# A change to a kernel

A Trainium2 kernel in Tile. Each change is traced through the code before it is run; then its result is given, and at the end why.

## The inputs

From the reference program:

~~~python
D_MODEL = 1024
BATCH = 1
SEQ = 512
DEPTH = 2
CHUNK = 64
PE_DIM = 256
EPS = 1e-6
M_HEADS = 4
M_DK = 256
M_DV = 256
M_QK = M_HEADS * M_DK
M_V = M_HEADS * M_DV
CONV_K = 4
R_HEADS = 4
R_DK = 256
R_DV = 512
R_QK = R_HEADS * R_DK
R_V = R_HEADS * R_DV
ROPE_BASE = 10000.0
D_FF = 4 * D_MODEL
IN_SIZES = (M_QK, M_QK, M_V, M_V, M_HEADS, M_HEADS, R_QK, R_QK, R_V, R_V, D_MODEL, D_MODEL)
N_IN = M_QK * 2 + M_V * 2 + M_HEADS * 2 + R_QK * 2 + R_V * 2 + D_MODEL * 2
F_GATE_OFFSET = M_QK * 2 + M_V * 2 + M_HEADS
kernel_name = "hybrid_mlstm_retention_griffin_block"
_drawn_inputs = setup_inputs
def setup_inputs(seed: int = 0) -> dict:
    key = jax.random.key(seed)
    ks = jax.random.split(key, 24)
    f32 = jnp.float32
    def nrm(k, shape, scale):
        return jax.random.normal(k, shape, f32) * scale
    def gain(k, shape):
        return 1.0 + 0.05 * jax.random.normal(k, shape, f32)
    b_in = nrm(ks[4], (DEPTH, N_IN), 0.02)
    f_bias = jnp.linspace(3.0, 6.0, M_HEADS, dtype=f32)[None, :] + nrm(ks[5], (DEPTH, M_HEADS), 0.1)
    b_in = b_in.at[:, F_GATE_OFFSET:F_GATE_OFFSET + M_HEADS].set(f_bias)
    return {
        "x": nrm(ks[0], (BATCH, SEQ, D_MODEL), 1.0),
        "p": nrm(ks[1], (DEPTH, BATCH, SEQ, PE_DIM), 1.0),
        "norm1_g": gain(ks[2], (DEPTH, D_MODEL)),
        "w_in": nrm(ks[3], (DEPTH, D_MODEL, N_IN), D_MODEL ** -0.5),
        "b_in": b_in,
        "conv_w": nrm(ks[6], (DEPTH, CONV_K, 2 * M_QK), CONV_K ** -0.5),
        "conv_b": nrm(ks[7], (DEPTH, 2 * M_QK), 0.02),
        "m_norm_g": gain(ks[8], (DEPTH, M_V)),
        "r_norm_g": gain(ks[9], (DEPTH, R_V)),
        "w_bm": nrm(ks[10], (DEPTH, M_V, D_MODEL), M_V ** -0.5),
        "w_br": nrm(ks[11], (DEPTH, R_V, D_MODEL), R_V ** -0.5),
        "w_out": nrm(ks[12], (DEPTH, D_MODEL, D_MODEL), D_MODEL ** -0.5),
        "norm2_g": gain(ks[13], (DEPTH, D_MODEL)),
        "w_ff1": nrm(ks[14], (DEPTH, D_MODEL, D_FF), D_MODEL ** -0.5),
        "b_ff1": nrm(ks[15], (DEPTH, D_FF), 0.02),
        "w_ff2": nrm(ks[16], (DEPTH, D_FF, D_MODEL), D_FF ** -0.5),
        "b_ff2": nrm(ks[17], (DEPTH, D_MODEL), 0.02),
        "norm3_g": gain(ks[18], (DEPTH, D_MODEL)),
        "w_pe_gate": nrm(ks[19], (DEPTH, D_MODEL, D_MODEL), D_MODEL ** -0.5),
        "w_pe": nrm(ks[20], (DEPTH, PE_DIM, D_MODEL), PE_DIM ** -0.5),
        "final_g": gain(ks[21], (D_MODEL,)),
    }
def setup_inputs(seed=0):
    import zlib
    import numpy as np
    out = dict(_drawn_inputs(seed))
    spreads = {}
    factors = {'conv_b': 8.0, 'm_norm_g': 3.27, 'r_norm_g': 2.972, 'b_ff2': 3.229, 'norm3_g': 7.145}
    for name, (base, spread) in spreads.items():
        noise = np.random.default_rng([zlib.crc32(name.encode()), seed]).standard_normal(out[name].shape)
        drawn = base * np.exp(spread * noise) if base else spread * noise
        out[name] = __import__('jax').numpy.asarray(drawn.astype(out[name].dtype))
    for name, factor in factors.items():
        out[name] = (out[name] * factor).astype(out[name].dtype)
    return out
~~~

## The kernel

This version passes the check below. Parts that the changes do not touch are left out, as marked.

~~~python
from contextlib import ExitStack
import numpy as np
import concourse.bass as bass
import concourse.tile as tile
from concourse import mybir
F32 = mybir.dt.float32
F32R = mybir.dt.float32r
AF = mybir.ActivationFunctionType
OP = mybir.AluOpType
SYNC = mybir.DependencyInfo(mybir.DependencyClass.Sync, mybir.DependencyReason.DATA)
ORDER = mybir.DependencyInfo(mybir.DependencyClass.NoSync, mybir.DependencyReason.DATA)
P = 128
T = 512
NT = T // P
D = 1024
KT = D // P
L = 2
H = 4
EPS = 1e-6
Q = 512
S = 256
UN = 1024
LOOK = 2
WARM = 20
NTMP = 6
RAWS = 4
PIECES = 3
PAD = 48
LAST = 4
SIGN = (1.0, -1.0)
CQ, CK, CV, CO, CI, CF = 0, 1024, 2048, 3072, 4096, 4100
CRQ, CRK, CRV, CRG, CGM, CGR = 4104, 5128, 6152, 8200, 10248, 11272
_B = {}
# ... lines 34 to 39 left out
NB = _nb
def ff_order():
    seq = [("f", 0, p) for p in range(4)]
    for b in range(3):
        seq.append(("f", b + 1, 0))
        seq += [("o", b, p) for p in range(4)]
        seq += [("f", b + 1, p) for p in range(1, 4)]
    return seq, [("o", 3, p) for p in range(4)]
PRODUCTS = {"P1": ("A", 0, 0), "P5": ("A", 1, 4), "P2": ("B", 0, 2), "P6": ("B", 1, 5), "P3": ("C", 0, 6),
            "P7": ("C", 1, 3), "P4": ("D", 0, 1)}
PIECE = {"A": ("B11", "t1"), "C": ("B22", "t3"), "B": ("B21",), "D": ()}
GIVEN = ("B11", "B12", "B21", "B22")
MADE = {"t1": ("B12", "B11"), "t3": ("B12", "B22"), "t2": ("t1", "B22"), "t4": ("t2", "B21")}
WIDE = {"P1": ("B11", 0), "P5": ("t1", 4), "P6": ("t2", 5), "P2": ("B21", 2), "P7": ("t3", 3), "P3": ("B22", 6),
        "P4": ("t4", 1)}
TURNS = [(x, u) for x in ("P1", "P5") for u in range(2)] + [(x, u) for u in range(2) for x in ("P6", "P2")]
TURNS += [(x, u) for x in ("P7", "P3", "P4") for u in range(2)]
HALVES = [(WIDE[x][0], u) for x, u in TURNS]
STEP, SHARE = 4.5, 0.7
TIME = {"PAIR": (9.9, 3.9), "WIDE": (5.45, 2.7)}
def parts_of(u):
    return {"PAIR": list(PIECE), "WIDE": HALVES}.get(u[0], [0])
READY = {"P1": 2, "P4": 2, "P5": 3, "P2": 4, "P6": 4, "P3": 4, "P7": 5}
def is_wide(g):
    return g[1][:2] == "rv"
def MADE_OF(g):
    return ("t1", "t3", "t2") if is_wide(g) else ("t1", "t3")
# ... lines 67 to 69 left out
        def rqk(h):
            return [("w_in", 0, c + k * 256) for k in (h, h + 1) for c in (CRQ, CRK)]
        def rg(h):
            return [("w_in", 0, CRG + h * 512 + 256 * p) for p in range(4)]
# ... lines 74 to 84 left out
def unit_list(i):
    u = [("IF",)]
    def t8(w, col, row=0):
        u.append(("T8", w, row, col))
    def v(col):
        for k in range(4):
            u.append(("V", k, col))
    def pair(g, p):
        u.append(("PAIR", (i, g), p))
    def mqk(h):
        for d in range(2):
            t8("w_in", CQ + h * 256 + d * P)
        for d in range(2):
            t8("w_in", CK + h * 256 + d * P)
    def mo(h):
        for d in range(2):
            t8("w_in", CO + h * 256 + d * P)
    def rqk(h):
        for a in range(2):
            pair(f"rqk{h // 2 * 2}", h % 2 * 2 + a)
    def rg(h):
        for a in range(2):
            pair(f"rg{h // 2 * 2}", h % 2 * 2 + a)
    def full(w, col=0, row=0, lo=0, hi=8):
        for c in range(lo, hi):
            t8(w, col + c * P, row)
# ... lines 111 to 122 left out
    mo(3)
    u.append(("WIDE", (i, "rv0"), 0))
    full("w_bm", 0, 0, 0, 4)
    rqk(0)
# ... lines 127 to 130 left out
    rg(0)
    u.append(("WIDE", (i, "rv2"), 0))
    rqk(2)
    rg(1)
# ... lines 135 to 141 left out
    full("w_out")
    def pairs(seq):
        for kind, b, p in seq:
            if kind == "f":
                t8("w_ff1", b * 1024 + 256 * p)
                t8("w_ff1", b * 1024 + 256 * p + P)
            else:
                pair(f"ff{b}", p)
    pairs(ff_order()[0])
    u.append(("PE", 0))
    u.append(("PE", 1))
    pairs(ff_order()[1])
    full("w_pe_gate")
    return u
def build(ctx, tc, ins, out):
    nc = tc.nc
    ve, ac, gp, te = nc.vector, nc.scalar, nc.gpsimd, nc.tensor
    units = [u for i in range(L) for u in unit_list(i)]
    NU = len(units)
    def pool(name, bufs, **kw):
        return ctx.enter_context(tc.tile_pool(name=name, bufs=bufs, **kw))
    def phase(name, side, bufs=1):
        return tc.alloc_tile_pool(name=name, bufs=bufs, side=side, reuse_waits="tile")
# ... lines 165 to 167 left out
    padp.tile([P, PAD], F32, name="pad")
    wpool = pool("w", PIECES)
    bpool = pool("big", 1)
    opool = pool("one", 1)
    psum = pool("ps", 8, space=bass.MemoryType.PSUM)
    cur = {}
    def shift(pl, side, start):
        if (side == "left") == start:
            pl.tile([P, 16 if start else 48], F32, name="shift", tag="shift")
# ... lines 177 to 179 left out
    bm_dram = tc.dram_tile([L, KT, P, T], F32, name="bm_spill")
    rv_dram = tc.dram_tile([L, 2, NT, P, T], F32, name="rv_spill")
    bc = cpool.tile([P, L, NB], F32, name="bc")
    nc.scalar.dma_start(bc[:, 0, :], ins["vecs"][0])
    ident = cpool.tile([P, P], F32, name="ident")
    ones_r = cpool.tile([P, P], F32R, name="ones_r")
    ones = ones_r.bitcast(F32)
    gp.memset(ones, 1.0)
    nhalf = cpool.tile([P, NT], F32, name="nhalf")
    gp.memset(nhalf, -0.5)
    def ps(name):
        return psum.tile([P, T], F32, name=name, tag="ps")
    def tmp(name, dt=F32):
        return cur["tmp"].tile([P, T], dt, name=name, tag="t", bufs=cur["ntmp"])
    def split(src, hi_ap, lo_ap):
        a = ac.activation(hi_ap, src, AF.Copy)
        return a, ve.tensor_sub(lo_ap, src, hi_ap.bitcast(F32))
    def in_order(kind, *new):
        for a, b in zip(cur.get(kind, ()), new):
            tc.add_manual_dep(b.ins, a.ins.name, ORDER, reason="order of the weights")
        cur[kind] = new
    index, given, sums = {}, {}, {}
    at = {"unit": 0, "credit": -12.0, "prep": 0, "load": 0, "whole": 0, "step": 0, "wpairs": 0, "wwide": 0}
    for g, v in groups().items():
        index[g] = len(index)
# ... lines 205 to 211 left out
    def block(g, x):
        return given[g, x] if x in GIVEN else sums[g, x]
    def flat(a):
        return a.rearrange("a p q -> (a p q)").rearrange("(r w) -> r w", r=P)
    def sum_steps():
        out = []
        for g in index:
            out += [(g, "t1", 0), (g, "t3", 0), (g, "t1", 1), (g, "t3", 1)]
            if is_wide(g):
                out += [(g, "t2", 0), (g, "t2", 1)]
        return out
    steps = sum_steps()
    made = {g: 0 for g in index}
    def step():
        g, x, a = steps[at["step"]]
        at["step"] += 1
        made[g] += 1
        kw = {"accum_op": OP.add} if a else {}
        dma = gp.dma_start(flat(block(g, x)), flat(block(g, MADE[x][a])), max_dma_last_dim=4096, **kw)
        tc.add_manual_dep(dma.ins, cur["mm"].ins.name, SYNC, reason="pace of the sums")
    def tick(kind=None):
        t, load = TIME.get(kind, (5.45, 1.5))
        at["credit"] += SHARE * t - load
        while at["step"] < len(steps) and at["credit"] >= 0:
            at["credit"] -= STEP * len(groups()[steps[at["step"]][0]]) / 4 if not is_wide(steps[at["step"]][0]) else STEP
            step()
    def next_unit():
        n = at["unit"]
        at["unit"] += 1
        tick(units[n][0])
        return n
    order = [(n, x) for n, u in enumerate(units) for x in parts_of(u)]
    place = {x: k for k, x in enumerate(order)}
    loads = [(n, x) for n, x in order if x != "D" and x not in (("t4", 0), ("t4", 1))]
    raws, pieces, kept = {}, {}, {}
    formed = {}
    room = unit_list(0).index(("T8", "w_out", 0, 0))
    cur["room"], cur["more"] = (), None
    def fill_raws(most=RAWS + 1):
        while at["load"] < len(loads) and len(raws) + len(kept) < most:
            n, x = loads[at["load"]]
            r = None
            if n in cur["room"] and cur["more"] not in raws:
                cur["more"] = n, x
                r = cur["low"].tile([P, UN], F32, name=f"wr{at['load']}", tag="wrx", bufs=1)
            elif len(raws) - (cur["more"] in raws) >= RAWS:
                break
            raws[n, x] = r = r or wpool.tile([P, UN], F32, name=f"wr{at['load']}", tag="wr", bufs=RAWS)
            if x:
                _, g, p = units[n]
                assert made[g] == 2 * len(MADE_OF(g)), (g, made[g], at["unit"])
                if is_wide(g):
                    in_order("load", nc.sync.dma_start(r, block(g, x[0])[x[1]]))
                else:
                    for k, y in enumerate(PIECE[x]):
                        in_order("load", nc.sync.dma_start(r[:, k * Q:(k + 1) * Q], block(g, y)[p]))
            else:
                in_order("load", nc.sync.dma_start(r, ins["wstream"][at["whole"]]))
                at["whole"] += 1
            at["load"] += 1
    def prep_next():
        n, x = order[at["prep"]]
        at["prep"] += 1
        fill_raws()
        w = Q if x == "D" else UN
        pl = cur["last"] if n >= NU - LAST else wpool
        kw = {"tag": "d", "bufs": 2} if x == "D" else {"tag": "l", "bufs": 2 * LAST} if pl is not wpool else {
            "tag": "w", "bufs": 2 * PIECES}
        wide = isinstance(x, tuple)
        nm = f"{x[0]}{x[1]}" if wide else x
        out_ = [pl.tile([P, w], F32R, name=f"w{a}{n}_{nm}", **kw) for a in "hl"]
        r = formed.pop((n, x), None)
        if r is None:
            r = raws.pop((n, x))
        in_order("prep", *split(r[:, :w], *out_))
        pieces[n, x] = out_
        if x == "A" or wide and x[0] == "t2":
            kept[n, x] = r
        elif x == "C":
            ve.tensor_tensor(raws[n, "B"][:, Q:], kept.pop((n, "A"))[:, Q:], r[:, :Q], OP.add)
# ... lines 292 to 294 left out
        elif wide and x[0] == "B21":
            t = cur["br"].tile([P, UN], F32, name=f"t4{n}_{x[1]}", tag=("ph", "pl")[x[1]])
            ve.tensor_tensor(t, kept.pop((n, ("t2", x[1]))), r, OP.add)
            formed[n, ("t4", x[1])] = t
    def ready(k):
        while at["prep"] < min(len(order), k + 1):
            prep_next()
    def unit(kind):
        n = next_unit()
        assert units[n][0] == kind, (units[n], kind)
        ready(place[n, 0] + LOOK)
        return units[n], *pieces.pop((n, 0))
    def mm3(o, sh, sl, mh, ml, first, last):
        te.matmul(o, sh, mh, start=first, stop=False)
        te.matmul(o, sh, ml, start=False, stop=False)
        cur["mm"] = te.matmul(o, sl, mh, start=False, stop=last)
    def t8(act, name):
        _, wh, wl = unit("T8")
        o = ps(name)
        for k in range(KT):
            s = slice(k * P, (k + 1) * P)
            mm3(o, wh[:, s], wl[:, s], act[0][k], act[1][k], k == 0, k == KT - 1)
            if k == 3:
                flush()
        return o
    def acts(pl, name):
        hi, lo = [], []
        for k in range(KT):
            hi.append(pl.tile([P, T], F32R, name=f"{name}h{k}", tag="ah", bufs=KT))
            lo.append(pl.tile([P, T], F32R, name=f"{name}l{k}", tag="al", bufs=KT))
        return hi, lo
    later = []
    def flush():
        while later:
            later.pop()()
    def run_pair(name, act, done):
# ... lines 331 to 333 left out
        def product(x):
# ... lines 335 to 349 left out
            done(x, o)
        def last():
            product("P4")
            for w in PIECE:
                del pieces[n, w]
# ... lines 355 to 360 left out
    def run_wide(name, act, done, mid=None):
        n = next_unit()
        assert units[n][0] == "WIDE", units[n]
        bank = {}
        for x, u in TURNS:
            y, j = WIDE[x]
            if u and x != "P6":
                tick("WIDE")
            if (x, u) == ("P6", 0):
                flush()
            if (x, u) == ("P7", 0) and mid:
                mid()
            b = {"P2": "b", "P5": "c", "P3": "c"}.get(x, "a")
            first = x in ("P1", "P2", "P5")
            if first and u == 0:
                bank[b] = [ps(f"{name}{b}{t}") for t in range(2)]
            ready(place[n, (y, u)] + LOOK)
            wh, wl = pieces.pop((n, (y, u)))
            for k in (2 * u, 2 * u + 1):
                h, l = act[k](j)
                s = slice(k % 2 * T, (k % 2 + 1) * T)
                f, e = first and k == 0, k == 3
                for t in range(2):
                    ts = slice(t * P, (t + 1) * P)
                    o = bank[b][t]
                    te.matmul(o, h[:, ts], wh[:, s], start=f, stop=False, skip_group_check=True)
                    te.matmul(o, h[:, ts], wl[:, s], start=False, stop=False, skip_group_check=True)
                    cur["mm"] = te.matmul(o, l[:, ts], wh[:, s], start=False, stop=e, skip_group_check=True)
            if u:
                for t in range(2):
                    done(x, t, bank[b][t])
    def pair_tiles(name, act, consume, y=None):
# ... lines 393 to 410 left out
        run_pair(name, act, done)
    def pair_operand(name, st, hi, lo):
        v = st.rearrange("p (q t) -> p q t", t=S)
        ve.tensor_tensor(v[:, 4:6, :], v[:, 1:3, :], v[:, 0:1, :].to_broadcast([P, 2, S]), OP.subtract)
        ve.scalar_tensor_tensor(v[:, 6, :], v[:, 5, :], -1.0, v[:, 1, :], OP.mult, OP.subtract)
        ve.scalar_tensor_tensor(v[:, 7, :], v[:, 6, :], -1.0, v[:, 3, :], OP.mult, OP.subtract)
        split(st[:, 4 * S:8 * S], hi[:, 3 * S:7 * S], lo[:, 3 * S:7 * S])
    def pair_quarters(st, hi, lo):
        split(st[:, S:4 * S], hi[:, 0:3 * S], lo[:, 0:3 * S])
    def operand_sums(name, t, hi, lo, u=None):
        u = u or [tmp(f"{name}u{a}") for a in range(2)]
        a, b = slice(0, S), slice(S, T)
        ve.tensor_tensor(u[0][:, a], t[0][:, b], t[0][:, a], OP.subtract)
        ve.tensor_tensor(u[0][:, b], t[1][:, a], t[0][:, a], OP.subtract)
        ve.scalar_tensor_tensor(u[1][:, a], u[0][:, b], -1.0, t[0][:, b], OP.mult, OP.subtract)
        ve.scalar_tensor_tensor(u[1][:, b], u[1][:, a], -1.0, t[1][:, b], OP.mult, OP.subtract)
        for a in range(2):
            split(u[a], hi[a], lo[a])
    def sevenfold(act, sums):
        def parts(k):
            def get(j):
                if j < 3:
                    a, c = ((2 * k, 1), (2 * k + 1, 0), (2 * k + 1, 1))[j]
                    return [t[a][:, c * S:(c + 1) * S] for t in act]
                a, c = 2 * k + (j - 3) // 2, (j - 3) % 2
                return [t[a][:, c * S:(c + 1) * S] for t in sums]
            return get
        return [parts(k) for k in range(4)]
    class Norm:
        def __init__(self, name, i, gain, act=None, j0=0, j1=NT):
            self.name, self.i, self.gain = name, i, gain
            self.n = j1 - j0
            self.s = slice(j0 * P, j1 * P)
            self.half = "2" if j0 else ""
            self.act = act
            self.sum = None
        def col(self, k):
            o, _ = _B[self.gain]
            return bc[:, self.i, o + k:o + k + 1]
        def tile(self, k, x):
            self.operand(k, x)
            self.square(k, x)
        def operand(self, k, x):
            hi, lo = self.act[0][k], self.act[1][k]
            ac.activation(hi, x, AF.Copy, scale=self.col(k))
            ve.scalar_tensor_tensor(lo, x, self.col(k), hi.bitcast(F32), OP.mult, OP.subtract)
        def square(self, k, x, pool=False):
            w = self.n * P
            x = x[:, self.s]
            if self.sum is None:
                pl = cur["last"] if self.half else opool
                sq = pl.tile([P, w if self.half else T], F32, name=f"{self.name}sum", tag="ssum", bufs=1)[:, :w]
            else:
                sq = tmp(f"{self.name}sq{k}")[:, :w]
            if pool:
                gp.tensor_tensor(sq, x, x, OP.mult)
            else:
                ac.activation(sq, x, AF.Square)
            if self.sum is None:
                self.sum = sq
            elif k == KT - 1 and self.n < NT:
                self.tail = sq
            elif k == KT - 1:
                ve.tensor_tensor(self.sum, self.sum, sq, OP.add)
            else:
                gp.tensor_tensor(self.sum, self.sum, sq, OP.add)
        def finish(self):
            n = self.name
            o = ps(f"{n}ss")
            for j in range(self.n):
                s = slice(j * P, (j + 1) * P)
                te.matmul(o[:, 2 * j:2 * j + 2], self.sum[:, s], ones[:, 0:2], start=True, stop=self.n == NT)
                if self.n < NT:
                    te.matmul(o[:, 2 * j:2 * j + 2], self.tail[:, s], ones[:, 0:2], start=False, stop=True)
            ms = cols.tile([P, NT], F32, name=f"{n}ms", tag="ms")[:, 0:self.n]
            ve.tensor_scalar(ms, o[:, 0:2 * self.n].rearrange("p (j e) -> p j e", e=2)[:, :, 0], 1.0 / D, EPS,
                             OP.mult, OP.add)
            self.c = cols.tile([P, NT], F32, name=f"{n}rc", tag="rc")
            gp.tensor_tensor(self.c[:, 0:self.n], ms, nhalf[:, 0:self.n], OP.pow)
        def whole(self):
            w = self.n * P
            d = tmp(f"{self.name}d")[:, :w]
            for j in range(self.n):
                s = slice(j * P, (j + 1) * P)
                ve.tensor_scalar(d[:, s], ident, self.c[:, j:j + 1], None, OP.mult)
            self.b = ps(f"{self.name}rp")[:, :w]
            te.matmul(self.b, ones, d, start=True, stop=True)
        def spread(self):
# ... lines 499 to 503 left out
                s = slice(j * P, (j + 1) * P)
                ve.tensor_scalar(dh[:, s], ident, self.c[:, j:j + 1], None, OP.mult)
                ve.scalar_tensor_tensor(dl[:, s], ident, self.c[:, j:j + 1], dh[:, s].bitcast(F32), OP.mult, OP.subtract)
            o = ps(f"{n}rp")
            te.matmul(o[:, :w], ones_r, dh, start=True, stop=False)
            te.matmul(o[:, :w], ones_r, dl, start=False, stop=True)
            pl = cur["last"] if self.half else opool
            self.b = pl.tile([P, w if self.half else T], F32, name=f"{n}rb", tag="rb", bufs=1)[:, :w]
            ac.activation(self.b, o[:, :w], AF.Copy)
    def bcol(i, n, k):
        o, _ = _B[n]
        return bc[:, i, o + k:o + k + 1]
    def rows_split_v(i, h, nm, n_, j, o, rc, bvt, vh, vl):
        t = tmp(f"{nm}v{j}")
# ... lines 518 to 521 left out
        if n_ == 2:
            d_h = vh[:, 0:516].rearrange("p (h c) -> p h c", c=258)
            d_l = vl[:, 0:516].rearrange("p (h c) -> p h c", c=258)
            gp.memset(d_h[:, :, 256:257].bitcast(F32), 1.0)
            gp.memset(d_h[:, :, 257:258].bitcast(F32), 0.0)
            gp.memset(d_l[:, :, 256:258].bitcast(F32), 0.0)
            s = t[:, :T].rearrange("p (h c) -> p h c", c=256)
            d_h, d_l = d_h[:, :, 0:256], d_l[:, :, 0:256]
# ... lines 530 to 533 left out
    def values(i, nm, act, rc, bv_ap, n_, mid=None):
# ... lines 535 to 537 left out
        for u in range(4):
            _, wh, wl = unit("V")
            if u == 1:
                flush()
            if u == 2 and mid:
                mid()
            for kk in range(2):
# ... lines 545 to 551 left out
        vh = [cur["low"].tile([P, 576], F32R, name=f"{nm}vh{j}", tag="vh", bufs=NT) for j in range(NT)]
        vl = [cur["low"].tile([P, 576], F32R, name=f"{nm}vl{j}", tag="vl", bufs=NT) for j in range(NT)]
# ... lines 554 to 556 left out
    def scores(nm, qh, ql, kh, kl, decay):
        flush()
        ph = cur["br"].tile([P, 1280], F32R, name=f"{nm}ph", tag="ph")
        pl = cur["br"].tile([P, 1280], F32R, name=f"{nm}pl", tag="pl")
# ... lines 561 to 575 left out
    def attend(nm, pt, vh, vl, c0, n, num):
        ph, pl, offs = pt
        for j in range(NT):
            o = ps(f"{nm}a{j}")
            for i in range(j + 1):
                s = slice(offs[i] + (j - i) * P, offs[i] + (j - i + 1) * P)
                mm3(o[:, :n], ph[:, s], pl[:, s], vh[i][:, c0:c0 + n], vl[i][:, c0:c0 + n], i == 0, i == j)
            ac.activation(num[:, j, :], o[:, :n], AF.Copy)
            if j == 0:
                flush()
    def head_stats(nm, num, dv):
        st = cols.tile([P, NT, 6], F32, name=f"{nm}st", tag="st")
        mv = cols.tile([P, NT, 2], F32, name=f"{nm}mv", tag="mv")
        for j in range(NT):
            ve.bn_stats(st[:, j, :], num[:, j, 0:dv])
            ve.bn_aggr(mv[:, j, :], st[:, j, :])
        return mv
    def head_scale(nm, num, dv, mv, sc):
        for j in range(NT):
            ve.tensor_scalar(num[:, j, 0:dv], num[:, j, 0:dv], mv[:, j, 0:1], sc[:, j:j + 1], OP.subtract, OP.mult)
    def back(nm, num, v):
        o = ps(f"{nm}t{v}")
        for j in range(NT):
            te.transpose(o[:, j * P:(j + 1) * P], num[:, j, v * P:(v + 1) * P], ident)
        return o
    def gated(nm, o, nrm, func, bias):
        g = tmp(f"{nm}g")
        if nrm:
            ve.tensor_tensor(g[:, :T], o, nrm.b, OP.mult)
            o = g[:, :T]
        ac.activation(g[:, :T], o, func, bias=bias)
        return g
    def gate_out(nm, gs, num, gcols, y, k0):
        for v, g in enumerate(gs):
            o = back(nm, num, v)
            ve.scalar_tensor_tensor(g[:, :T], o, gcols[v], g[:, :T], OP.mult, OP.mult)
            split(g[:, :T], y[0][k0 + v], y[1][k0 + v])
    def gate_rows(i, o, nrm):
        n = f"l{i}g"
        b = bcol(i, "bif", 0)
        F_, I_ = slice(32, 32 + H), slice(0, H)
# ... lines 617 to 645 left out
        rr = cur["br"].tile([P, T], F32R, name=n + "rr", tag="rr")[0:32 + H]
# ... lines 647 to 649 left out
        c = cur["br"].tile([P, 1280], F32, name=n + "c", tag="ph")
# ... lines 651 to 664 left out
    def gate_cols(i, c, m):
        n = f"l{i}g"
        I_ = slice(0, H)
# ... lines 668 to 672 left out
        ct = cpool.tile([P, 40], F32, name=n + "ct", tag="ct")
        ve.tensor_copy(ct, tp[:, 0:40])
        em = cpool.tile([P, NT, H], F32, name=n + "em", tag="em")
        ac.activation(em, tp[:, 40:56].rearrange("p (j h) -> p j h", h=H), AF.Exp, scale=-1.0)
        return ct, em
    def big(name, dt):
        return [bpool.tile([P, T], dt, name=f"{name}{k}", tag="big", bufs=KT) for k in range(KT)]
    x = big("x0", F32)
    xa_pool = phase("xa0", "right")
# ... lines 682 to 684 left out
    n1 = Norm("l0n1", 0, "g1", acts(xa_pool, "l0n1"))
# ... lines 686 to 696 left out
    for i in range(L):
# ... lines 698 to 704 left out
        sel = cur["br"].tile([P, H, P], F32R, name=f"l{i}sel", tag="sel")[0:32 + H]
# ... lines 706 to 712 left out
        negb = cols.tile([P, 16], F32, name=f"l{i}negb", tag="negb")
        gp.tensor_scalar(negb, bc[:, i, ob:ob + 16], -1.0, None, OP.mult)
        cbp = cols.tile([P, 16], F32, name=f"l{i}cbp", tag="cbp")
# ... lines 716 to 720 left out
        fix = cols.tile([P, 3, 16], F32, name=f"l{i}fix", tag="fix", bufs=1)
# ... lines 722 to 751 left out
        def qk_tiles(nm):
            t = [[cur["low"].tile([P, T], F32R, name=f"{nm}{a}{b}{d}", tag=f"qk{b}", bufs=4)
                  for b in "hl"] for a in "qk" for d in range(2)]
            return ([t[0][0], t[1][0]], [t[0][1], t[1][1]], [t[2][0], t[3][0]], [t[2][1], t[3][1]])
        def m_qk(h, act, nrm, between=None):
            nm = f"l{i}m{h}"
            qk = qk_tiles(nm)
            for d in range(4):
                o = t8(act, f"{nm}z{d}")
                conv_evac(o, f"{nm}{d}", 8 * (d // 2) + 2 * h + d % 2, qk[2 * (d // 2)][d % 2],
                          qk[2 * (d // 2) + 1][d % 2], d < 2, nrm)
                if between:
                    between(d)
            return qk
        def m_scores(h, qk):
# ... lines 767 to 769 left out
            rb = cur["br"].tile([P, T], F32, name=f"{nm}rb", tag="dec")
            ac.activation(rb, o, AF.Copy)
            def decay(a):
                w = T - a * P
                d = tmp(f"{nm}D{a}")
                x_ = 4 * gblk[a, a] + h
                ve.tensor_scalar(d[:, 0:P], rb[:, a * P:(a + 1) * P], gct[:, x_:x_ + 1], 0.0, OP.add, OP.min)
                ac.activation(d[:, 0:P], d[:, 0:P], AF.Exp)
                for j in range(a + 1, NT):
                    x_ = 4 * gblk[a, j] + h
                    ac.activation(d[:, (j - a) * P:(j - a + 1) * P], rb[:, j * P:(j + 1) * P], AF.Exp,
                                  bias=gct[:, x_:x_ + 1])
                gp.affine_select(d[:, 0:P], d[:, 0:P], [[1, P]], OP.is_ge, 0.0, base=0, channel_multiplier=-1)
                return d[:, :w]
            return scores(nm, qk[0], qk[1], qk[2], qk[3], decay)
        def m_attend(h, pt, vv):
            nm = f"l{i}m{h}"
            num = cur["low"].tile([P, NT, 512], F32, name=f"{nm}num", tag="num")
            num = num.rearrange("p a b -> p (a b)")[:, 0:NT * 258].rearrange("p (j c) -> p j c", c=258)
            attend(nm, pt, vv[0], vv[1], (h % 2) * 258, 258, num)
            q = cols.tile([P, NT], F32, name=f"{nm}q", tag="den")
# ... lines 791 to 796 left out
            hv = cols.tile([P, NT], F32, name=f"{nm}hv", tag="hv")
# ... lines 798 to 801 left out
        def m_gates(h, act, nrm):
            return [gated(f"l{i}m{h}o{v}", t8(act, f"l{i}m{h}o{v}"), nrm, AF.Sigmoid, bcol(i, "bo", 2 * h + v))
                    for v in range(2)]
        def m_back(h, gs, num):
            gate_out(f"l{i}m{h}o", gs, num, [bcol(i, "gmn", 2 * h + v) for v in range(2)], ym, 2 * h)
        def r_qk(h):
            nm = f"l{i}r{h}"
            qk = qk_tiles(nm)
            def rope(a, bn):
                b = [bcol(i, bn, 2 * h + d) for d in range(2)]
                def consume(y):
                    for d in range(2):
                        u = tmp(f"{nm}{bn}u{d}")
                        w = tmp(f"{nm}{bn}w{d}")
                        ve.scalar_tensor_tensor(u, y[0], b[0], trig[d], OP.add, OP.mult)
                        ve.scalar_tensor_tensor(w, y[1], b[1], trig[1 - d], OP.subtract, OP.mult)
                        ve.tensor_tensor(u, u, w, (OP.add, OP.subtract)[d])
                        split(u, qk[2 * a][d], qk[2 * a + 1][d])
                return consume
            for a, bn in ((0, "brq"), (1, "brk")):
                pair_tiles(f"{nm}{bn}", xs, rope(a, bn))
            return qk
        def r_scores(h, qk):
            dg = cur["br"].tile([P, T], F32, name=f"l{i}r{h}dg", tag="dec")
            nc.scalar.dma_start(dg, ins["decay"][h])
            return scores(f"l{i}r{h}", qk[0], qk[1], qk[2], qk[3], lambda a: dg[:, 0:T - a * P])
        def r_attend(h, pt, vv):
            nm = f"l{i}r{h}"
            num = cur["low"].tile([P, NT, 512], F32, name=f"{nm}num", tag="num")
            attend(nm, pt, vv[0], vv[1], 0, 512, num)
            mv = head_stats(nm, num, 512)
            hv = cols.tile([P, NT], F32, name=f"{nm}hv", tag="hv")
            gp.tensor_scalar(hv, mv[:, :, 1], EPS, None, OP.add)
            gp.tensor_tensor(hv, hv, nhalf, OP.pow)
            head_scale(nm, num, 512, mv, hv)
            return num
        def r_gates(h, w, gs):
            def consume(g):
                for d in range(2):
                    ac.activation(g[d], g[d], AF.Silu, bias=bcol(i, "brg", 4 * h + 2 * w + d), scale=SIGN[d])
                    gs[2 * w + d] = g[d]
            pair_tiles(f"l{i}r{h}o{w}", xs, consume)
        def r_out(h, num, y, gs=None):
            nm = f"l{i}r{h}o"
            if gs is None:
                gs = {}
                r_gates(h, 0, gs)
            r_gates(h, 1, gs)
            for v in range(4):
                o = back(nm, num, v)
                if v == 0:
                    flush()
                ve.scalar_tensor_tensor(gs[v], o, bcol(i, "grn", 4 * h + v), gs[v], OP.mult, OP.mult)
                split(gs[v], y[0][(4 * h) % 8 + v], y[1][(4 * h) % 8 + v])
        def gm_gates(p):
            def consume(g):
                for d in range(2):
                    ac.activation(g[d], g[d], AF.Sigmoid, bias=bcol(i, "bgm", 2 * p + d), scale=SIGN[d])
                    gm[2 * p + d] = g[d]
            pair_tiles(f"l{i}bgm{p}", xs, consume)
        def gm_tile(c, act, nrm):
            g = gated(f"l{i}bgm{c}", t8(act, f"l{i}bgm{c}"), nrm, AF.Sigmoid, bcol(i, "bgm", c))
            nc.scalar.dma_start(gm_dram[i, c], g)
        low = cur["br"].tile([P, KT, T], F32R, name=f"l{i}xnl", tag="xn")
        xn = [None] * KT, [low[:, k, :] for k in range(KT)]
        def xn_tile(k, x=x):
            t = tmp(f"l{i}xnr{k}")
            ve.scalar_tensor_tensor(t, x[k], n1.col(k), n1.b, OP.mult, OP.mult)
            xn[0][k] = bpool.tile([P, T], F32R, name=f"l{i}xnh{k}", tag="big", bufs=KT)
            split(t, xn[0][k], xn[1][k])
        def xs_sums(k):
            t = [tmp(f"l{i}xsr{k}{a}") for a in range(2)]
            for a in range(2):
                ve.tensor_tensor(t[a], *[v[2 * k + a].bitcast(F32) for v in xn], OP.add)
            operand_sums(f"l{i}xs{k}", t, *[v[2 * k:2 * k + 2] for v in xs_t])
        def bias_rows(off):
            return bass.AP(tensor=ins["bv"].tensor, offset=i * 3072 + off, ap=[[0, P], [1, T]])
        def mv_vals(pr, act, rc, mid=None):
            return values(i, f"l{i}m{pr}", act, rc, bias_rows(pr * 512), 2, mid)
        def value_tiles(nm):
            return [[cur["low"].tile([P, 576], F32R, name=f"{nm}v{a}{j}", tag=f"v{a}", bufs=NT) for j in range(NT)]
                    for a in "hl"]
        def rv_vals(h, mid=None):
# ... lines 885 to 888 left out
            y = [[cur["low"].tile([P, T], F32, name=f"{nm}y{d}{j}", tag="qk" + "hl"[d], bufs=4) for j in range(NT)]
                 for d in range(2)]
            v = value_tiles(nm)
            def head0(j):
                split(y[0][j], v[0][j][:, :T], v[1][j][:, :T])
            def head1(j):
                gp.dma_start(rv_dram[i, h // 2, j], y[1][j])
            def done(x, t, o):
                a, b = t, 2 + t
                if x == "P1":
                    ve.tensor_tensor(y[0][b], o, bv[0], OP.add)
                elif x == "P2":
                    ve.tensor_tensor(y[0][b], o, y[0][b], OP.add)
                    head0(b)
                elif x == "P4":
                    ve.tensor_tensor(y[0][a], o, bv[0], OP.add)
                    head0(a)
                elif x == "P5":
                    ve.tensor_tensor(y[1][a], o, bv[1], OP.subtract)
                elif x == "P6":
                    ve.tensor_tensor(y[1][b], o, bv[1], OP.subtract)
                elif x == "P3":
                    ve.scalar_tensor_tensor(y[1][b], o, -1.0, y[1][b], OP.mult, OP.subtract)
                    head1(b)
                else:
                    ve.scalar_tensor_tensor(y[1][a], o, -1.0, y[1][a], OP.mult, OP.subtract)
                    head1(a)
            run_wide(f"{nm}v", xs, done, mid)
            return v
        def rv_load(h):
            v = value_tiles(f"l{i}r{h}")
            for j in range(NT):
                t = tmp(f"l{i}r{h}vr{j}")
                gp.dma_start(t, rv_dram[i, h // 2, j])
                split(t, v[0][j][:, :T], v[1][j][:, :T])
            return v
        ym = acts(cur["br"], f"l{i}ym")
        qk = qk_tiles(f"l{i}m0")
        held = []
        for d in range(4):
            o = t8(xa, f"l{i}m0z{d}")
            if d == 1:
                n1.finish()
            if d == 2:
                n1.spread()
                grows, grow_c, grow_m, gblk = gate_rows(i, og, n1)
                for o_, a in held:
                    conv_evac(o_, *a)
            a = (f"l{i}m0{d}", 8 * (d // 2) + d % 2, qk[2 * (d // 2)][d % 2], qk[2 * (d // 2) + 1][d % 2], d < 2, n1)
            if d < 2:
                held.append((o, a))
            else:
                conv_evac(o, *a)
        vv = mv_vals(0, xa, n1.c)
        gct, gem = gate_cols(i, grow_c, grow_m)
        gm = {}
        for c in range(2):
            gm_tile(c, xa, n1)
        pt = m_scores(0, qk)
        qk = m_qk(1, xa, n1, xn_tile)
        num = m_attend(0, pt, vv)
        gs = m_gates(0, xa, n1)
        xn_tile(4)
        gm_tile(2, xa, n1)
        xn_tile(5)
        m_back(0, gs, num)
        xn_tile(6)
        xn_tile(7)
        xa_pool.release()
        xs_pool = phase(f"xs{i}", act_side)
        shift(xs_pool, act_side, True)
# ... lines 960 to 967 left out
        vv = mv_vals(1, xn, None, lambda: m_back(1, gs, num))
# ... lines 969 to 971 left out
        xs_sums(2)
        num = m_attend(2, pt, vv)
        gs = m_gates(2, xn, None)
        gm_tile(3, xn, None)
# ... lines 976 to 978 left out
        gs = m_gates(3, xn, None)
        num = m_attend(3, pt, vv)
        vv = rv_vals(0, lambda: m_back(3, gs, num))
        trig = [cur["br"].tile([P, T], F32, name=f"l{i}{n}", tag=g) for n, g in (("cos", "sel"), ("sin", "rr"))]
        for t, n in zip(trig, ("cos", "sin")):
            nc.scalar.dma_start(t, ins[n])
        def bm_tile(c):
            if c < 4:
                gm[c] = tmp(f"l{i}gml{c}")
                nc.scalar.dma_start(gm[c], gm_dram[i, c])
            o = t8(ym, f"l{i}bm{c}")
            g = gm.pop(c)
            ve.tensor_tensor(g, o, g, OP.mult)
            nc.scalar.dma_start(bm_dram[i, c], g)
# ... lines 993 to 996 left out
            gm_gates(p)
            bm_tile(2 * p)
            bm_tile(2 * p + 1)
        pt = r_scores(0, qk)
        qk = r_qk(1)
        num = r_attend(0, pt, vv)
        gs = {}
        r_gates(0, 0, gs)
        vv = rv_load(1)
        pt = r_scores(1, qk)
        yr = acts(cur["br"], f"l{i}yr0")
        r_out(0, num, yr, gs)
        num = r_attend(1, pt, vv)
        vv = rv_vals(2)
        qk = r_qk(2)
        gs = {}
        r_gates(1, 0, gs)
        pt = r_scores(2, qk)
        r_out(1, num, yr, gs)
        num = r_attend(2, pt, vv)
        qk = r_qk(3)
        for c in range(KT):
            o = t8(yr, f"l{i}br0{c}")
            t = tmp(f"l{i}brs{c}")
            ac.activation(t[:, :T], o, AF.Copy)
            nc.scalar.dma_start(br_dram[i, c], t[:, :T])
        vv = rv_load(3)
        pt = r_scores(3, qk)
        yr = acts(cur["br"], f"l{i}yr1")
        r_out(2, num, yr)
        num = r_attend(3, pt, vv)
        r_out(3, num, yr)
        mh, ml = [], []
        gr = {}
        def gr_gates(p):
            def consume(g):
                for d in range(2):
                    ac.activation(g[d], g[d], AF.Sigmoid, bias=bcol(i, "bgr", 2 * p + d), scale=SIGN[d])
                    gr[2 * p + d] = g[d]
            pair_tiles(f"l{i}gr{p}", xs, consume)
        for c in range(KT):
# ... lines 1038 to 1046 left out
            ve.tensor_tensor(u, u, t, OP.add)
            tg, nn = ("qk", T) if c < 4 else ("v", 576)
            hh = cur["low"].tile([P, nn], F32R, name=f"l{i}mh{c}", tag=f"{tg}h", bufs=4)
            ll = cur["low"].tile([P, nn], F32R, name=f"l{i}ml{c}", tag=f"{tg}l", bufs=4)
            split(u, hh[:, :T], ll[:, :T])
            mh.append(hh[:, :T])
            ml.append(ll[:, :T])
        cur["br"].release()
        xs_pool.release()
        if i == L - 1:
            x_pool = phase("x", act_side)
            whole = x_pool.tile([P, KT, T], F32, name=f"l{i}x", tag="x")
# ... lines 1059 to 1064 left out
        n2 = Norm(f"l{i}n2", i, "g2", acts(n2_pool, f"l{i}n2"))
        for c in range(KT):
            o = t8((mh, ml), f"l{i}wo{c}")
            ve.tensor_tensor(x[c], o, x[c], OP.add)
            n2.tile(c, x[c])
# ... lines 1070 to 1074 left out
        def ff1(b, p):
            nm = f"l{i}f{b}{p}"
            hid[b, p] = [cur["ff"].tile([P, 7 * S], F32R, name=f"l{i}h{a}{b}{p}", tag=f"h{a}", bufs=5) for a in "hl"]
            st = cur["ff"].tile([P, 8 * S], F32, name=nm + "st", tag="st", bufs=2)
            def evac(d, o):
                a = st[:, d * T:(d + 1) * T]
                ve.tensor_tensor(a, o, n2.b, OP.mult)
                ac.activation(a, a, AF.Relu, bias=bcol(i, "bf1", 8 * b + 2 * p + d))
                ac.activation(a, a, AF.Square)
            o = t8(n2.act, f"{nm}0")
            if b == 0 and p == 0:
                n2.finish()
                o1 = t8(n2.act, f"{nm}1")
                n2.spread()
                evac(0, o)
                evac(1, o1)
            else:
                evac(0, o)
                evac(1, t8(n2.act, f"{nm}1"))
            pair_quarters(st, *hid[b, p])
            pair_operand(nm, st, *hid[b, p])
        def tile3(c):
            n3.tile(c, x[c])
        def ff2(b, p):
            started = set()
            def add(q, o, op):
                y = x[2 * p + q // 2][:, (q % 2) * S:(q % 2 + 1) * S]
                if b == 0 and q not in started:
                    started.add(q)
                    ve.scalar_tensor_tensor(y, y, bcol(i, "bf2", 2 * p + q // 2), o, OP.add, op)
                else:
                    ve.tensor_tensor(y, y, o, op)
            def done(x_, o):
                if x_ in ("P1", "P2"):
                    add(1, o, OP.add)
                elif x_ == "P5":
                    add(2, o, OP.subtract)
                elif x_ in ("P6", "P3"):
                    add(3, o, OP.subtract)
                elif x_ == "P7":
                    add(2, o, OP.subtract)
                elif x_ == "P4":
                    add(0, o, OP.add)
                    if b == 3 and p == 3:
                        tile3(6)
                        tile3(7)
                if b == 3 and p and x_ in ("P6", "P7"):
                    tile3(2 * p - 2 + (x_ == "P7"))
            def parts(k):
                h, l = hid[b, k]
                return lambda j: (h[:, j * S:(j + 1) * S], l[:, j * S:(j + 1) * S])
            run_pair(f"l{i}o{b}{p}", [parts(k) for k in range(4)], done)
        first, rest = ff_order()
        for kind, b, p in first:
            if kind == "o":
                ff2(b, p)
                continue
            if (b, p) == (3, 1):
                pth, ptl = [cur["ff"].tile([P, 2, T], F32R, name=f"l{i}pt{a}", tag=f"h{a}", bufs=5) for a in "hl"]
                for k in range(2):
                    t = tmp(f"l{i}ptr{k}")
                    nc.scalar.dma_start(t, ins["pT"][i, k])
                    split(t, pth[:, k, :], ptl[:, k, :])
            ff1(b, p)
        n2_pool.release()
        n3_pool = phase(f"n3{i}", act_side)
        n3 = Norm(f"l{i}n3", i, "g3", acts(n3_pool, f"l{i}n3"))
        pe = n3_pool.tile([P, KT, T], F32, name=f"l{i}pe", tag="pe")
        for u in range(2):
            _, wh, wl = unit("PE")
            for c in range(4):
                o = ps(f"l{i}pe{u}{c}")
                for k in range(2):
                    s = slice((2 * c + k) * P, (2 * c + k + 1) * P)
                    mm3(o, wh[:, s], wl[:, s], pth[:, k, :], ptl[:, k, :], k == 0, k == 1)
                ac.activation(pe[:, 4 * u + c, :], o, AF.Copy)
        for _, b, p in rest:
            ff2(b, p)
        flush()
        shift(cur["ff"], ph_side, False)
        cur["ff"].release()
        last = i == L - 1
        if last:
            cur["last"] = phase("last", ph_side, LAST)
        else:
            xa_pool = phase(f"xa{i + 1}", ph_side)
        cur["tmp"], cur["ntmp"] = phase(f"pg{i}", ph_side), 7
        nn = ([Norm(f"l{i}n4{a}", i, "gf", None, 2 * a, 2 * a + 2) for a in range(2)] if last
              else [Norm(f"l{i + 1}n1", i + 1, "g1", acts(xa_pool, f"l{i + 1}n1"))])
        def pe_evac(o, c, s, nn):
            w = s.stop - s.start
            t = tmp(f"l{i}pgt{c}_{s.start}")[:, :w]
            ve.tensor_tensor(t, o[:, :w], n3.b[:, s], OP.mult)
            ac.activation(t, t, AF.Sigmoid)
            ve.tensor_tensor(t, t, pe[:, c, s], OP.mult)
            ve.tensor_tensor(x[c][:, s], x[c][:, s], t, OP.add)
            for n in nn:
                if last:
                    n.square(c, x[c])
                else:
                    n.tile(c, x[c])
        for c in range(KT - LAST if last else KT):
            o = t8(n3.act, f"l{i}pg{c}")
            if c == 0:
                n3.finish()
                held = o
                continue
            if c == 1:
                n3.spread()
                pe_evac(held, 0, slice(0, T), nn)
                if not last:
                    nc.scalar.dma_start(xs_dram[0], x[0])
            pe_evac(o, c, slice(0, T), nn)
            if not last:
                nc.scalar.dma_start(xs_dram[c], x[c])
        n1 = nn[0]
        if not last:
            cur["tmp"].release()
            n3_pool.release()
    def final(n, c0, c1):
        v = whole[:, c0:c1, n.s]
        ve.tensor_tensor(v, v, n.b.rearrange("p (a t) -> p a t", a=1).to_broadcast([P, c1 - c0, n.n * P]), OP.mult)
        nc.sync.dma_start(out[c0:c1, :, n.s].rearrange("c p t -> p c t"), v)
# ... lines 1198 to 1227 left out
    def put(x):
        k = x.shape[0] // P
        blocks.append(x.reshape(k, P, -1).transpose(1, 0, 2).reshape(P, -1))
# ... lines 1231 to 1265 left out
        def put(n, x, off=0):
            o, _ = _B[n]
            x = x.reshape(-1, P).T
            v[i, :, o + off:o + off + x.shape[1]] = x
# ... lines 1270 to 1292 left out
def _tables():
    inv = (10000.0 ** (-np.arange(0, 256, 2) / 256.0)).astype(np.float32)
    ang = np.arange(T, dtype=np.float32)[:, None] * inv[None, :]
    cos = np.ascontiguousarray(np.cos(ang).T.astype(np.float32))
    sin = np.ascontiguousarray(np.sin(ang).T.astype(np.float32))
    lg = np.log(np.float32(1.0) - np.exp2(np.float32(-5.0) - np.arange(H, dtype=np.float32))).astype(np.float32)
    df = np.arange(T)[None, :] - np.arange(P)[:, None]
    dec = np.stack([np.where(df >= 0, np.exp(np.maximum(df, 0) * np.float64(g)) / 16.0, 0.0) for g in lg])
    sel = np.zeros((H, H, P), np.float32)
    for h in range(H):
        sel[h, h, :] = 1.0
    return cos, sin, dec.astype(np.float32), sel
def kernel(**inputs):
# ... lines 1306 to 1322 left out
    aps = {n: nc.dram_tensor(n, v.shape, mybir.dt.from_np(v.dtype), kind="ExternalInput").ap()
           for n, v in arrays.items()}
    out = nc.dram_tensor("out", (KT, P, T), F32, kind="ExternalOutput").ap()
# ... lines 1326 to 1331 left out
~~~

## The check

Each version is built for the chip and then run in the instruction-level simulator with its race detector on. The run must end, and the outputs must be finite and agree with the reference within bounds. A version can fail by a data race, a semaphore race, a deadlock, NaN or inf, wrong values, a read of memory that it has not written, or a refusal by the build. The simulator fills memory that was never written with NaN and refuses most reads of bytes that still belong to an earlier tile. Tile gives a tile its slot at its first write; tiles of one tag take their slots in the order in which the code first writes them, while other ready work may be reordered; a deadlock over slots is found when the kernel is built. The race detector takes semaphore waits and drains, with what follows from them, as order. Queue order serves between TensorE's matmuls and transposes, except in the row-tile case below; on another engine it does not order a compute instruction's write after an earlier compute instruction's read, whatever the distance. It also counts as data races, when nothing orders them, two engines on one PSUM bank and 32-partition quadrant, reads included; two matmuls from different row tiles of one tiling mode into one bank and quadrant; and two Pool instructions in which different Q7 cores both read or both write the same 16 partitions, the cores being counted from each operand's start partition. A wait on an engine's compute instruction covers its earlier compute instructions. Most reads of SBUF or PSUM bytes last written under another tensor's name are refused, padding included.

## Change 1, to the kernel above

~~~diff
--- before.py
+++ after.py
@@ -149,8 +149,8 @@
                 pair(f"ff{b}", p)
     pairs(ff_order()[0])
     u.append(("PE", 0))
+    pairs(ff_order()[1])
     u.append(("PE", 1))
-    pairs(ff_order()[1])
     full("w_pe_gate")
     return u
 def build(ctx, tc, ins, out):
@@ -247,14 +247,22 @@
     formed = {}
     room = unit_list(0).index(("T8", "w_out", 0, 0))
     cur["room"], cur["more"] = (), None
-    def fill_raws(most=RAWS + 1):
+    wide0 = unit_list(0).index(("WIDE", (0, "rv0"), 0))
+    heads = [n + i * NU // L for i in range(L) for n in range(wide0, room)]
+    cur["next"] = None
+    def norm_tile():
+        return opool.tile([P, 2 * T], F32, name="nr", tag="nr", bufs=1)
+    def fill_raws(most=RAWS + 2):
         while at["load"] < len(loads) and len(raws) + len(kept) < most:
             n, x = loads[at["load"]]
             r = None
-            if n in cur["room"] and cur["more"] not in raws:
+            if n in heads and x and cur["next"] not in raws and cur["next"] not in kept:
+                cur["next"] = n, x
+                r = norm_tile()
+            elif n in cur["room"] and cur["more"] not in raws:
                 cur["more"] = n, x
                 r = cur["low"].tile([P, UN], F32, name=f"wr{at['load']}", tag="wrx", bufs=1)
-            elif len(raws) - (cur["more"] in raws) >= RAWS:
+            elif len(raws) - (cur["more"] in raws) - (cur["next"] in raws) >= RAWS:
                 break
             raws[n, x] = r = r or wpool.tile([P, UN], F32, name=f"wr{at['load']}", tag="wr", bufs=RAWS)
             if x:
@@ -437,7 +445,8 @@
             return get
         return [parts(k) for k in range(4)]
     class Norm:
-        def __init__(self, name, i, gain, act=None, j0=0, j1=NT):
+        def __init__(self, name, i, gain, act=None, j0=0, j1=NT, own=None):
+            self.own = own
             self.name, self.i, self.gain = name, i, gain
             self.n = j1 - j0
             self.s = slice(j0 * P, j1 * P)
@@ -458,8 +467,11 @@
             w = self.n * P
             x = x[:, self.s]
             if self.sum is None:
-                pl = cur["last"] if self.half else opool
-                sq = pl.tile([P, w if self.half else T], F32, name=f"{self.name}sum", tag="ssum", bufs=1)[:, :w]
+                if self.half:
+                    sq = cur["last"].tile([P, w], F32, name=f"{self.name}sum", tag="ssum", bufs=1)
+                else:
+                    self.own = self.own or norm_tile()
+                    sq = self.own[:, 0:w]
             else:
                 sq = tmp(f"{self.name}sq{k}")[:, :w]
             if pool:
@@ -507,8 +519,7 @@
             o = ps(f"{n}rp")
             te.matmul(o[:, :w], ones_r, dh, start=True, stop=False)
             te.matmul(o[:, :w], ones_r, dl, start=False, stop=True)
-            pl = cur["last"] if self.half else opool
-            self.b = pl.tile([P, w if self.half else T], F32, name=f"{n}rb", tag="rb", bufs=1)[:, :w]
+            self.b = self.own[:, T:T + w]
             ac.activation(self.b, o[:, :w], AF.Copy)
     def bcol(i, n, k):
         o, _ = _B[n]
@@ -915,13 +926,14 @@
                     head1(a)
             run_wide(f"{nm}v", xs, done, mid)
             return v
-        def rv_load(h):
+        def rv_fetch(h):
             v = value_tiles(f"l{i}r{h}")
             for j in range(NT):
-                t = tmp(f"l{i}r{h}vr{j}")
-                gp.dma_start(t, rv_dram[i, h // 2, j])
-                split(t, v[0][j][:, :T], v[1][j][:, :T])
+                gp.dma_start(v[1][j][:, :T].bitcast(F32), rv_dram[i, h // 2, j])
             return v
+        def rv_split(v):
+            for hi, lo in zip(*v):
+                split(lo[:, :T].bitcast(F32), hi[:, :T], lo[:, :T])
         ym = acts(cur["br"], f"l{i}ym")
         qk = qk_tiles(f"l{i}m0")
         held = []
@@ -1000,10 +1012,11 @@
         pt = r_scores(0, qk)
         qk = r_qk(1)
         num = r_attend(0, pt, vv)
+        vv = rv_fetch(1)
         gs = {}
         r_gates(0, 0, gs)
-        vv = rv_load(1)
         pt = r_scores(1, qk)
+        rv_split(vv)
         yr = acts(cur["br"], f"l{i}yr0")
         r_out(0, num, yr, gs)
         num = r_attend(1, pt, vv)
@@ -1014,14 +1027,15 @@
         pt = r_scores(2, qk)
         r_out(1, num, yr, gs)
         num = r_attend(2, pt, vv)
+        vv = rv_fetch(3)
         qk = r_qk(3)
         for c in range(KT):
             o = t8(yr, f"l{i}br0{c}")
             t = tmp(f"l{i}brs{c}")
             ac.activation(t[:, :T], o, AF.Copy)
             nc.scalar.dma_start(br_dram[i, c], t[:, :T])
-        vv = rv_load(3)
         pt = r_scores(3, qk)
+        rv_split(vv)
         yr = acts(cur["br"], f"l{i}yr1")
         r_out(2, num, yr)
         num = r_attend(3, pt, vv)
@@ -1138,9 +1152,9 @@
             ff1(b, p)
         n2_pool.release()
         n3_pool = phase(f"n3{i}", act_side)
-        n3 = Norm(f"l{i}n3", i, "g3", acts(n3_pool, f"l{i}n3"))
+        n3 = Norm(f"l{i}n3", i, "g3", acts(n3_pool, f"l{i}n3"), own=n2.own)
         pe = n3_pool.tile([P, KT, T], F32, name=f"l{i}pe", tag="pe")
-        for u in range(2):
+        def embed(u):
             _, wh, wl = unit("PE")
             for c in range(4):
                 o = ps(f"l{i}pe{u}{c}")
@@ -1148,9 +1162,12 @@
                     s = slice((2 * c + k) * P, (2 * c + k + 1) * P)
                     mm3(o, wh[:, s], wl[:, s], pth[:, k, :], ptl[:, k, :], k == 0, k == 1)
                 ac.activation(pe[:, 4 * u + c, :], o, AF.Copy)
+                if c == 1:
+                    flush()
+        embed(0)
         for _, b, p in rest:
             ff2(b, p)
-        flush()
+        embed(1)
         shift(cur["ff"], ph_side, False)
         cur["ff"].release()
         last = i == L - 1
@@ -1159,8 +1176,8 @@
         else:
             xa_pool = phase(f"xa{i + 1}", ph_side)
         cur["tmp"], cur["ntmp"] = phase(f"pg{i}", ph_side), 7
-        nn = ([Norm(f"l{i}n4{a}", i, "gf", None, 2 * a, 2 * a + 2) for a in range(2)] if last
-              else [Norm(f"l{i + 1}n1", i + 1, "g1", acts(xa_pool, f"l{i + 1}n1"))])
+        nn = ([Norm(f"l{i}n4{a}", i, "gf", None, 2 * a, 2 * a + 2, n3.own) for a in range(2)] if last
+              else [Norm(f"l{i + 1}n1", i + 1, "g1", acts(xa_pool, f"l{i + 1}n1"), own=n3.own)])
         def pe_evac(o, c, s, nn):
             w = s.stop - s.start
             t = tmp(f"l{i}pgt{c}_{s.start}")[:, :w]
~~~

### Trace

1. The hunks, in order.
- `unit_list`: `("PE", 1)` moves behind the four `("o", 3, p)` pairs; unit indices only.
- `fill_raws`: `heads`, `cur["next"]`, `norm_tile()` (opool, tag `nr`, bufs 1, [128, 1024] fp32); `most` goes from 5 to 6; some raw loads land in `nr`.
- `Norm.__init__`: new `own`.
- `square`: the sum becomes `own[:, 0:w]`; a norm with `self.half` set keeps `ssum` in `cur["last"]`.
- `spread`: `self.b = self.own[:, T:T + w]`; tag `rb` goes.
- `rv_load` becomes `rv_fetch` (GpSimd DMA into the `vl` tiles viewed as F32) and `rv_split` (split in place).
- Heads 1 and 3: the fetch moves earlier, the split follows `r_scores`.
- `n3` takes `n2.own`; the PE loop becomes `embed(u)` with `flush()` at `c == 1`; `embed(1)` replaces the bare `flush()`.
- `nn` takes `n3.own`.

2. Unit order. The code runs `embed(0)`, four `ff2(3, p)`, `embed(1)`, then the `w_pe_gate` units, which matches the new list. `at["whole"]` counts non-pair units only: PE0, PE1, gate tiles, the same sequence as before. `pth` and `ptl` are read by `embed(1)` before `cur["ff"].release()`. Tag `hh` has 5 slots: `hid[3, 0..3]` plus `pth`. `pth` is made at (3, 1), after `("o", 2, 3)`, whose deferred `last()` still reads `hid[2, *]` and is flushed in the first `t8` of `ff1(3, 1)`. No later tile of that tag is asked for, so the longer life of `pth` blocks nothing. The deferred `last()` of `ff2(3, 3)` runs at `c == 1` of `embed(1)`, ahead of the first `t8(n3.act, ...)`, so `tile3(6)` and `tile3(7)` write before that read.

3. Space. `ssum` plus `rb` were 2048 + 2048 bytes per partition; `nr` is 4096. `spread` loses its `rb` branch for `cur["last"]`. No growth.

4. The chain of `nr` tiles. One slot. Layer 0: `n1.square(0)` makes tile N1. Its last printed read is `xn_tile(7)`, through `n1.b`. Then come raws in `heads`, then `n2` makes N2. N2 is shared by `n2`, `n3`, and the next `n1` or the `n4` halves.
Can a raw be traced before N1's last read? `heads` starts at `WIDE rv0`. Between `xn_tile(7)` and that unit lie four V units, the gates of heads 2 and 3 and `gm_tile(3)`, nine units at least. The lookahead is `LOOK` 2 plus at most 6 raws, 8 entries. The first `nr` load is therefore traced after `xn_tile(7)`.
At the far end, `heads` stops before `w_out` column 0. The last pair is consumed before `n2.tile(0, x[0])`, so the slot is free for N2.

5. Release of an `nr` raw, in `WIDE rv0`. Load order: B11 0/1, t1 0/1, t2 0, B21 0, t2 1, B21 1, t3, B22. (B11, 0) takes `nr`. Its prep pops it after `fill_raws()`, and the next fill hands `nr` to a new load. That load waits on the sync queue for the split of (B11, 0), already traced, whose own load is earlier in the `in_order("load")` chain.
If (t2, 0) holds `nr`, it stays in `kept` until the prep of (B21, 0); `cur["next"] not in kept` blocks a second `nr` tile meanwhile. A "B" raw has its upper half written by the prep of C while still in `raws`, which also blocks reuse.
Can five `wr` tiles be live on four slots? With `nr` in `raws` and one `wr` raw in `kept`: 4 + 1 + 1 = 6 stops at `most`, five `wr` live. The fifth load waits for the kept raw, released by the prep of its partner, whose raw is the next load in order and already issued. The wait resolves. Outside `heads` the `>= RAWS` break still caps `raws` at 4, plus `wrx` and an `nr` raw that is still in `raws`. Lines 292 to 294 of `prep_next` are left out.

6. The `made` assert. One more entry of lookahead reaches a group one load earlier: `assert made[g] == 2 * len(MADE_OF(g))`. The credit depends on `groups()` and the left-out unit lines, so the count cannot be formed. Moving PE1 delays one credit of 0.7 × 5.45 − 1.5 = 2.3 past four pair ticks of 0.7 × 9.9 − 3.9 = 3.0; it returns before the next layer's groups are loaded. The point stays open.

7. Shared bytes in N2. `n2.sum` [0:512] is read by the matmuls of `n2.finish()` at (b, p) = (0, 0). `n3.square(0)` overwrites it much later, and the tile's history gives the wait. `n3.spread()` writes [512:1024] after the last `evac` read of `n2.b`.
Gate loop, not last: c = 0 runs `n3.finish()`, reading `n3.sum`. c = 1 runs `n3.spread()`, then `pe_evac` lets the next `n1.square(0)` overwrite [0:512]. The read precedes the write in trace order. `n3.b` is last read at c = 7; the next `n1.spread()` overwrites it in the next layer.
Last layer: half 0 sums into N2[0:256], half 1 into `ssum`. `whole()` puts `b` in PSUM. Lines 1198 to 1227 are left out, so whether a half calls `spread()` is not shown.

8. `rv_fetch`, slots and order. Tags `vh` and `vl` have 4 slots each. Head 0's four `vl` tiles are last read by `attend` in `r_attend(0)`, traced before the fetch. The spill was written by `head1` in `rv_vals(0)`, and Tile orders the DRAM tile. Later GpSimd work behind the fetch includes `step()` sums, paced on `cur["mm"]`; `attend` needs none of them. The DMA is F32 to F32, so no cast. The same holds for head 3 after `r_attend(2)`.

9. `rv_split`, values. `ac.activation(hi, lo as F32, Copy)` reads first; `ve.tensor_sub(lo, lo, hi)` then reads `hi`, so it waits for the activation. Input and output overlap exactly, element for element, and both inputs start at partition 0. `attend` reads only columns 0:512, all written.

10. `rv_split`, legality. The `vl` tile is F32R and is a matmul operand. It now has a writer through an F32 view: the DMA. The Trainium skill, in "DMA: Bandwidth & Descriptors", says a float32r destination always counts as a cast, so the bitcast skips that conversion. The last writer before every matmul is `tensor_sub` with an F32R output, which covers all 512 columns read. Whether the build looks at every writer of an F32R operand or the last, the Trainium skill does not say. The printed data flow delivers converted values.

11. Weighing. Steps 2 to 5 and 7 to 9 close on printed lines, with no fault that is certain. Two build refusals remain possible: the F32-view DMA into an F32R tile, then the `made` assert. The riskiest new access is that DMA into `v[1][j]`, closed by `split(lo[:, :T].bitcast(F32), hi[:, :T], lo[:, :T])`, which rewrites those bytes as F32R before `attend`. The forecast is a pass, with a refusal by the build as the likeliest alternative.

Verdict before the run: it passes the check (chance of passing: 57 in 100).

### Result

The version passed the check. It also gave the right result on a Trainium2 chip.

## Why change 1 passed

A near version deadlocked:

~~~text
DeadlockException: Deadlock detected!
Tile nr_22693 (needed by I-22694, InstActivation from kernel.py::480) is waiting for a slot of tag 'nr' (without tag= or offset=, a tile's tag is its name) of pool 'one' (bufs=1); all of that tag's slots are held by nr_18994.
Tile l1pgt4_256_22971 (needed by I-22972, InstTensorTensor from kernel.py::1184) is waiting for a slot of tag 't' of pool 'pg1' (bufs=7); all of that tag's slots are held by l1n40sq1_22702, l1n40sq2_22744, l1n40sq3_22784, l1n40sq4_22832, l1n40sq5_22866, l1n40sq6_22900, l1n40sq7_22934.
If the tiles on a line above must be live at the same time, raise bufs= for their tag or give some of them another tag.
[cut]
~~~

From that version to this one:

~~~diff
--- before.py
+++ after.py
@@ -1177,5 +1177,5 @@
             xa_pool = phase(f"xa{i + 1}", ph_side)
         cur["tmp"], cur["ntmp"] = phase(f"pg{i}", ph_side), 7
-        nn = ([Norm(f"l{i}n4{a}", i, "gf", None, 2 * a, 2 * a + 2) for a in range(2)] if last
+        nn = ([Norm(f"l{i}n4{a}", i, "gf", None, 2 * a, 2 * a + 2, n3.own) for a in range(2)] if last
               else [Norm(f"l{i + 1}n1", i + 1, "g1", acts(xa_pool, f"l{i + 1}n1"), own=n3.own)])
         def pe_evac(o, c, s, nn):
~~~

The weak point is the new tag `nr`: `norm_tile()` asks `opool` for a tile with `bufs=1`, so a second `nr` tile gets the slot only when every reader of the first has finished. The rule is the builder's slot rule, and the message states it: tiles of one tag that must be live together need more slots or another tag.

In the near version the last layer's halves get no `own`. Half 0 has `j0 = 0`, so `self.half` is empty and `square` runs `self.own = self.own or norm_tile()`. That new tile, `nr_22693`, is first needed by an activation, the Square of column 0, after `n3.spread()`. The slot holder `nr_18994` is the tile of `n2` and `n3`, the last `nr` tile asked for before it, since `heads` stops before `w_out`; its upper half `n3.b` is still read by every later `pe_evac`.

Half 0's squares `l1n40sq1` to `l1n40sq6` cannot be added into a sum that has no slot, and `l1n40sq7`, kept as `self.tail`, is read only by the matmuls of `finish()` that follow those on the sum; together they fill all 7 slots of tag `t`. Then `l1pgt4_256`, whose first write reads `n3.b[:, s]`, gets no slot, and the holder is never released. The build finds this cycle; no program results.

Passing `n3.own` closes it: half 0 sums into `own[:, 0:256]`, bytes that `n3.finish()` has already read, apart from `n3.b` at 512:1024, and no second `nr` tile is asked for.

The trace in hindsight. Steps 4 and 7 decided it: N2 is shared down to the `n4` halves, so half 0 takes no new `nr` tile. The count of nine units in step 4 stands: four V units, two gate units each for heads 2 and 3, and one for `gm_tile(3)`. The pass settles the open `made` assert of step 6 and the F32-view DMA of step 10, which also ran correctly on the chip. Steps 2, 5 and 7 leaned on left-out lines of `run_pair`, `prep_next` and the final gate columns. Step 11 ranked the DMA as riskiest; the `nr` slot was what broke nearby.

To carry over. When several short-lived tiles are merged into one tag with `bufs=1`, list every call that can ask for a new tile of that tag, default arguments and fallback branches included, and check that the holder's last access is traced before that tile's first write, or at least does not wait for that write, directly or through other slots.
